# A change to a kernel

A Trainium2 kernel in raw Bass. Each change is traced through the code before it is run; then its result is given, and at the end why.

## The inputs

From the reference program:

~~~python
D_MODEL = 1024
BATCH = 1
SEQ = 1024
DEPTH = 1
CHUNK = 64
MEM_LEN = 256
CONV_WIDTH = D_MODEL // 2
CONV_K = 3
SB_HEADS = 8
SB_HEAD_DIM = 64
SB_WIDTH = SB_HEADS * SB_HEAD_DIM
MIX_WIDTH = CONV_WIDTH + SB_WIDTH
Q_BLOCK = 128
XA_HEADS = 4
XA_HEAD_DIM = D_MODEL // XA_HEADS
XA_WIDTH = XA_HEADS * XA_HEAD_DIM
N_EXPERTS = 32
TOP_K = 4
D_EXPERT = D_MODEL
SWIGLU_ALPHA = 1.702
SWIGLU_LIMIT = 7.0
MOE_BLOCK = 128
EPS = 1e-6
kernel_name = "hybrid_shortconv_stickbreaking_memxattn_moe"
_drawn_inputs = setup_inputs
def setup_inputs(seed: int = 0) -> dict:
    key = jax.random.key(seed)
    ks = jax.random.split(key, 24)
    f32 = jnp.float32
    L = DEPTH
    def nrm(k, shape, scale):
        return jax.random.normal(k, shape, f32) * scale
    def gain(k, shape):
        return 1.0 + 0.05 * jax.random.normal(k, shape, f32)
    return {
        "x": nrm(ks[0], (BATCH, SEQ, D_MODEL), 1.0),
        "mem": nrm(ks[1], (BATCH, MEM_LEN, D_MODEL), 1.0),
        "g_mix": gain(ks[2], (L, D_MODEL)),
        "w_in": nrm(ks[3], (L, D_MODEL, 3 * MIX_WIDTH), D_MODEL ** -0.5),
        "w_conv": nrm(ks[4], (L, CONV_K, CONV_WIDTH), CONV_K ** -0.5),
        "g_conv_out": gain(ks[5], (L, CONV_WIDTH)),
        "g_sb_out": gain(ks[6], (L, SB_WIDTH)),
        "w_out": nrm(ks[7], (L, MIX_WIDTH, D_MODEL), MIX_WIDTH ** -0.5),
        "g_xattn": gain(ks[8], (L, D_MODEL)),
        "g_mem": gain(ks[9], (L, D_MODEL)),
        "w_xq": nrm(ks[10], (L, D_MODEL, XA_WIDTH), D_MODEL ** -0.5),
        "w_xkv": nrm(ks[11], (L, D_MODEL, 2 * XA_WIDTH), D_MODEL ** -0.5),
        "w_xo": nrm(ks[12], (L, XA_WIDTH, D_MODEL), XA_WIDTH ** -0.5),
        "g_ffn": gain(ks[13], (L, D_MODEL)),
        "w_router": nrm(ks[14], (L, D_MODEL, N_EXPERTS), D_MODEL ** -0.5),
        "b_router": nrm(ks[15], (L, N_EXPERTS), 0.01),
        "w_gate_up": nrm(ks[16], (L, N_EXPERTS, D_MODEL, 2 * D_EXPERT), D_MODEL ** -0.5),
        "b_gate_up": nrm(ks[17], (L, N_EXPERTS, 2 * D_EXPERT), 0.01),
        "w_down": nrm(ks[18], (L, N_EXPERTS, D_EXPERT, D_MODEL), D_EXPERT ** -0.5),
        "b_down": nrm(ks[19], (L, N_EXPERTS, D_MODEL), 0.01),
        "g_final": gain(ks[20], (D_MODEL,)),
    }
def setup_inputs(seed=0):
    import zlib
    import numpy as np
    out = dict(_drawn_inputs(seed))
    spreads = {}
    factors = {'g_xattn': 4.876,
     'g_mem': 3.705,
     'b_router': 11.936,
     'b_gate_up': 33.683,
     'b_down': 39.054}
    for name, (base, spread) in spreads.items():
        noise = np.random.default_rng([zlib.crc32(name.encode()), seed]).standard_normal(out[name].shape)
        drawn = base * np.exp(spread * noise) if base else spread * noise
        out[name] = __import__('jax').numpy.asarray(drawn.astype(out[name].dtype))
    for name, factor in factors.items():
        out[name] = (out[name] * factor).astype(out[name].dtype)
    return out
~~~

## The kernel

This version passes the check below. Parts that the changes do not touch are left out, as marked.

~~~python
from contextlib import ExitStack
import concourse.bass as bass
from concourse import mybir
f32 = mybir.dt.float32
f32r = mybir.dt.float32r
bf16 = mybir.dt.bfloat16
i32 = mybir.dt.int32
u32 = mybir.dt.uint32
ALU = mybir.AluOpType
ACT = mybir.ActivationFunctionType
AX = mybir.AxisListType.X
P = 128
# ... lines 13 to 20 left out
NE, TOPK = 32, 4
# ... lines 22 to 27 left out
RAW = 4
UNIT = 2048
# ... lines 30 to 45 left out
class Ring:
    def __init__(self, nc, ctx, units):
        self.nc, self.units = nc, units
        self.raw = ctx.enter_context(nc.sbuf_tensor("w_raw", [P, RAW, UNIT], f32))
        self.ready = [ctx.enter_context(nc.semaphore(f"w_loaded{s}")) for s in range(RAW)]
        self.hi_done = ctx.enter_context(nc.semaphore("w_hi_done"))
        self.lo_done = ctx.enter_context(nc.semaphore("w_lo_done"))
    def load(self, sp, n):
        if n >= len(self.units):
            return
        if n >= RAW:
            sp.wait_ge(self.lo_done, n - RAW + 1)
        ap = self.units[n]
        dst = self.raw[:, n % RAW, :].rearrange("p (k c) -> p k c", k=ap.shape[1])
        sp.dma_start(dst, ap).then_inc(self.ready[n % RAW], 16)
    def hi(self, act, n, dst):
        act.wait_ge(self.ready[n % RAW], 16 * (n // RAW + 1))
        self.nc.scalar.copy(dst, self.raw[:, n % RAW, :]).then_inc(self.hi_done, 1)
    def lo(self, dve, n, hi, dst):
        dve.wait_ge(self.hi_done, n + 1)
        self.nc.vector.tensor_tensor(dst, self.raw[:, n % RAW, :], hi.bitcast(f32),
                                     ALU.subtract).then_inc(self.lo_done, 1)
# ... lines 68 to 71 left out
class RowNorm:
    def __init__(self, nc, ctx, name, src, ready, gain, gain_ready, ident, eps, banks, dest, hn_free=None, scratch=None):
# ... lines 74 to 81 left out
        self.sumsq_done, self.rms_done, self.inv_done, self.rows_done, self.turned, self.hi_done, \
            self.lo_done = [ctx.sem(f"{name}_{s}") for s in
# ... lines 84 to 108 left out
    def pe_turn(self, pe, t):
        pe.wait_ge(self.rows_done, t + 1)
        nb = len(self.banks)
        for q in range(2):
            n = 2 * t + q
            if n >= nb:
                pe.wait_ge(self.lo_done, n - nb + 1)
# ... lines 116 to 127 left out
    def dve_lo(self, dve, t):
        for q in range(2):
            hi, lo = self.dest(t, q)
            dve.wait_ge(self.hi_done, 2 * t + q + 1)
            self.nc.vector.tensor_tensor(lo, self.bank(t, q), hi.bitcast(f32),
                                         ALU.subtract).then_inc(self.lo_done, 1)
class Kit:
    pass
def constants(nc, ctx, k):
    def sb(name, shape, dt=f32):
        return ctx.enter_context(nc.sbuf_tensor(name, shape, dt))
# ... lines 139 to 142 left out
    made = ctx.enter_context(nc.semaphore("consts_made"))
# ... lines 144 to 155 left out
def stage_projections(nc, k, x, g_mix, w_conv):
    with Stage(nc) as ctx:
        def sb(name, shape, dt=f32):
            return ctx.enter_context(nc.sbuf_tensor(name, shape, dt))
# ... lines 160 to 162 left out
        w_hi, w_lo = sb("p_whi", [P, SL, UNIT], f32r), sb("p_wlo", [P, SL, UNIT], f32r)
# ... lines 164 to 201 left out
        with nc.Block() as block:
            @block.sync
            def _(sp):
                sp.dma_start(gain, gain_row(g_mix)).then_inc(g_in, 16)
                for t in range(TT):
# ... lines 207 to 210 left out
                    if t == 1:
# ... lines 212 to 215 left out
                        for n in range(RAW):
                            k.ring.load(sp, n)
                for n in range(RAW, 12 + RAW):
                    k.ring.load(sp, n)
                sp.wait_ge(wc_in, 48)
            @block.scalar
            def _(act):
# ... lines 223 to 227 left out
                for n in range(SL):
                    k.ring.hi(act, n, w_hi[:, n, :])
                g = 0
                for n in range(12):
# ... lines 232 to 245 left out
                    if n + SL < 12:
                        act.wait_ge(mm_done, unit_end[n])
                        k.ring.hi(act, n + SL, w_hi[:, n % SL, :])
            @block.vector
            def _(dve):
# ... lines 251 to 255 left out
                for n in range(SL):
                    k.ring.lo(dve, n, w_hi[:, n, :], w_lo[:, n, :])
                dve.wait_ge(wc_in, 48)
                g = steps = 0
                for n in range(12):
# ... lines 261 to 291 left out
                    if n + SL < 12:
                        k.ring.lo(dve, n + SL, w_hi[:, n % SL, :], w_lo[:, n % SL, :])
            @block.tensor
            def _(pe):
                for t in range(TT):
                    norm.pe_turn(pe, t)
                pe.wait_ge(norm.lo_done, 2 * TT)
                for g, (n, kind, f, th) in enumerate(groups):
                    if g == 0 or groups[g - 1][0] != n:
                        pe.wait_ge(k.ring.lo_done, n + 1)
# ... lines 302 to 316 left out
def stage_stick(nc, k):
    with Stage(nc) as ctx:
        def sb(name, shape, dt=f32):
            return ctx.enter_context(nc.sbuf_tensor(name, shape, dt))
# ... lines 321 to 335 left out
        NS, ZB = len(steps), 5
# ... lines 337 to 344 left out
        with nc.Block() as block:
            @block.gpsimd
            def _(pool):
                nc.gpsimd.memset(neg_ones[:, :], -1.0).then_inc(made, 1)
                nc.gpsimd.memset(mask[:, :], 0.0).then_inc(made, 1)
                pool.wait_ge(made, 2)
                nc.gpsimd.affine_select(out=neg_tri[:, :], in_=neg_ones[:, :], compare_op=ALU.is_ge, fill=0.0,
                                        base=0, pattern=[[-1, P]], channel_multiplier=1).then_inc(made, 1)
                nc.gpsimd.affine_select(out=mask[:, :], in_=mask[:, :], compare_op=ALU.is_ge, fill=-1e30,
                                        base=-1, pattern=[[1, P]], channel_multiplier=-1).then_inc(made, 1)
                for n, (pair, T, j, h, c0, first, final) in enumerate(steps):
                    if final:
                        continue
                    pool.wait_ge(sp_done, n + 1)
                    if n >= 4:
                        pool.wait_ge(cum_done, n - 1)
                    new, old = later[:, h, j % 2, :], later[:, h, (j + 1) % 2, :]
                    if first:
                        nc.gpsimd.tensor_copy(new[:, c0:N], S[:, n % 3, c0:N]).then_inc(later_done, 1)
                        continue
                    p0 = max(0, (j + 1) * P - T * N)
                    pool.wait_ge(later_done, later_count[n - 2])
                    nc.gpsimd.tensor_tensor(new[:, p0:N], old[:, p0:N], S[:, n % 3, p0:N], ALU.add
                                            ).then_inc(later_done, 1)
                    if p0 > c0:
                        nc.gpsimd.tensor_copy(new[:, c0:p0], S[:, n % 3, c0:p0]).then_inc(later_done, 1)
            @block.tensor
            def _(pe):
                pe.wait_ge(made, 4)
                for i in range(NS + 4):
                    if i < NS:
                        pair, T, j, h, c0, first, final = steps[i]
                        if i >= ZB:
                            pe.wait_ge(a_done, i - ZB + 1)
                        r = slice(64 * h, 64 * h + 64)
                        diag = j >= 4 * T
                        last = nc.tensor.matmul(z(i)[:, c0:N], k.k[r, pair, j * P:(j + 1) * P],
                                                k.q[r, pair, T * N + c0:(T + 1) * N], start=True, stop=True)
                        if diag:
                            last = nc.tensor.matmul(z(i)[:, c0:c0 + P], k.ident_bf[:, :], mask[:, :],
                                                    start=False, stop=True, skip_group_check=True)
                        last.then_inc(z_done, 1)
                    n = i - 3
                    if 0 <= n < NS:
                        pair, T, j, h, c0, first, final = steps[n]
                        pe.wait_ge(sp_done, n + 1)
                        last = nc.tensor.matmul(z(n)[:, c0:N], neg_tri[:, :], S[:, n % 3, c0:N], start=False,
                                                stop=True, skip_group_check=True)
                        if not first:
                            p0 = max(0, (j + 1) * P - T * N)
                            pe.wait_ge(later_done, later_count[n - 2])
                            last = nc.tensor.matmul(z(n)[:, p0:N], neg_ones[:, :], later[:, h, (j + 1) % 2, p0:N],
                                                    start=False, stop=True, skip_group_check=True)
                        last.then_inc(cum_done, 1)
                    n = i - 4
                    if 0 <= n < NS:
                        pair, T, j, h, c0, first, final = steps[n]
                        unit = pair * 2 + T
                        if first and unit >= 2:
                            pe.wait_ge(o_done, unit - 1)
                        pe.wait_ge(a_done, n + 1)
                        nc.tensor.matmul(ps[64 * h:64 * h + 64, o_bank(n), c0:N],
                                         k.v[:, j, (2 * pair + h) * HD:(2 * pair + h + 1) * HD],
                                         A[:, n % 3, c0:N], start=first, stop=final,
# ... lines 409 to 414 stand in the diff
                        act.wait_ge(z_done, i + 1)
                        if i >= 3:
                            act.wait_ge(l_done, i - 2)
                        nc.scalar.activation(E[:, i % 3, c0:N], z(i)[:, c0:N], ACT.Exp).then_inc(e_done, 1)
                    n = i - 1
                    if 0 <= n < NS:
                        c0 = steps[n][4]
                        act.wait_ge(cap_done, n + 1)
                        if n >= 3:
                            act.wait_ge(sp_done, n - 2)
                        nc.scalar.activation(L[:, n % 3, c0:N], E[:, n % 3, c0:N], ACT.Ln, bias=1.0
                                             ).then_inc(l_done, 1)
                    n = i - 4
                    if 0 <= n < NS:
                        c0 = steps[n][4]
                        act.wait_ge(cum_done, n + 1)
                        if n >= 3:
                            act.wait_ge(av_done, n - 2)
                        nc.scalar.activation(A[:, n % 3, c0:N], z(n)[:, c0:N], ACT.Exp).then_inc(a_done, 1)
            @block.vector
            def _(dve):
                for i in range(NS + 6):
                    if i < NS:
                        c0 = steps[i][4]
                        dve.wait_ge(e_done, i + 1)
                        nc.vector.tensor_scalar(E[:, i % 3, c0:N], E[:, i % 3, c0:N], 2.0 ** 60, None, ALU.min
                                                ).then_inc(cap_done, 1)
                    n = i - 1
                    if 0 <= n < NS:
                        c0 = steps[n][4]
                        dve.wait_ge(l_done, n + 1)
                        if n >= 3:
                            dve.wait_ge(cum_done, n - 2)
                            dve.wait_ge(later_done, max(1, later_count[n - 3]))
                        nc.vector.tensor_tensor(S[:, n % 3, c0:N], z(n)[:, c0:N], L[:, n % 3, c0:N], ALU.max
                                                ).then_inc(sp_done, 1)
                    n = i - 6
                    if 0 <= n < NS and steps[n][6] and steps[n][3] == 1:
                        pair, T = steps[n][0:2]
                        dve.wait_ge(av_done, n + 1)
                        nc.vector.tensor_copy(k.o[:, pair, T * N:(T + 1) * N], ps[:, o_bank(n), :]
                                              ).then_inc(o_done, 1)
def stage_mixer_norms(nc, k, g_conv, g_sb):
    with Stage(nc) as ctx:
        def sb(name, shape, dt=f32):
            return ctx.enter_context(nc.sbuf_tensor(name, shape, dt))
        def sem(name):
            return ctx.sem(name)
        ps = k.ps
        ones, blk = sb("mn_ones", [P, P]), sb("mn_blocks", [P, P])
        sq = sb("mn_sq", [P, 2, N])
        root, inv = sb("mn_root", [P, 2, N]), sb("mn_inv", [P, 2, N])
        out = sb("mn_out", [P, 2, N])
        gt = sb("mn_gain", [P, 8])
        made, g_in, sq_done, ss_done, root_done, inv_done, out_done, hi_done, lo_done = (
            sem("mn_" + s) for s in ("made", "g_in", "sq", "ss", "root", "inv", "out", "hi", "lo"))
        jobs = []
        for th in range(2):
            jobs.append(([(k.y, f) for f in range(4)], th, ones, CW, 0))
        for pair in range(4):
            for th in range(2):
# ... lines 476 to 482 left out
        with nc.Block() as block:
# ... lines 484 to 535 left out
            def _(dve):
                dve.wait_ge(g_in, 32)
                for ji, (tiles, th, _, _, base) in enumerate(jobs):
# ... lines 539 to 543 left out
                    for m, (src, f) in enumerate(tiles):
                        n = out_at[ji] + m
                        if n >= 2:
                            dve.wait_ge(lo_done, n - 1)
# ... lines 548 to 552 left out
                        nc.vector.tensor_tensor(k.act_lo[:, base + m, cols], out[:, n % 2, :],
                                                k.act_hi[:, base + m, cols].bitcast(f32), ALU.subtract
                                                ).then_inc(lo_done, 1)
def stage_memory(nc, k, mem, g_mem, first_unit):
    with Stage(nc) as ctx:
        def sb(name, shape, dt=f32):
            return ctx.enter_context(nc.sbuf_tensor(name, shape, dt))
# ... lines 560 to 563 left out
        w_hi, w_lo = sb("m_whi", [P, SL, UNIT], f32r), sb("m_wlo", [P, SL, UNIT], f32r)
# ... lines 565 to 572 left out
        with nc.Block() as block:
            @block.sync
            def _(sp):
# ... lines 576 to 578 left out
                for n in range(first_unit + RAW, first_unit + 8 + RAW):
                    k.ring.load(sp, n)
            @block.scalar
            def _(act):
# ... lines 583 to 587 left out
                for n in range(SL):
                    k.ring.hi(act, first_unit + n, w_hi[:, n, :])
                for n in range(8):
# ... lines 591 to 598 left out
                    if n + SL < 8:
                        k.ring.hi(act, first_unit + n + SL, w_hi[:, n % SL, :])
            @block.vector
            def _(dve):
# ... lines 603 to 607 left out
                for n in range(8):
                    if n >= SL:
                        dve.wait_ge(mm_done, 2 * (n - SL) + 2)
                    k.ring.lo(dve, first_unit + n, w_hi[:, n % SL, :], w_lo[:, n % SL, :])
            @block.tensor
            def _(pe):
                for t in range(2):
                    norm.pe_turn(pe, t)
                pe.wait_ge(norm.lo_done, 4)
                for n in range(8):
                    pe.wait_ge(k.ring.lo_done, first_unit + n + 1)
# ... lines 619 to 633 left out
def stage_residual(nc, k, name, x_from, x_to, gain_ap, first_unit, router=None):
    with Stage(nc) as ctx:
        def sb(nm, shape, dt=f32):
            return ctx.enter_context(nc.sbuf_tensor(f"{name}_{nm}", shape, dt))
# ... lines 638 to 640 left out
        w_hi, w_lo = sb("whi", [P, 4, UNIT], f32r), sb("wlo", [P, 4, UNIT], f32r)
# ... lines 642 to 659 left out
        with nc.Block() as block:
            @block.sync
            def _(sp):
# ... lines 663 to 668 left out
                for n in range(first_unit + RAW, first_unit + 4 + RAW):
                    k.ring.load(sp, n)
# ... lines 671 to 687 left out
            def _(act):
                for n in range(4):
                    k.ring.hi(act, first_unit + n, w_hi[:, n, :])
                for t in range(TT + 1):
# ... lines 692 to 695 left out
                    elif t:
                        for q in range(2):
# ... lines 698 to 700 left out
                            nc.scalar.copy(ht[:, (t - 1) % 2, 4 * q:4 * q + 4, :], norm.bank(t - 1, q)
                                           ).then_inc(norm.lo_done, 1)
            @block.vector
            def _(dve):
                for n in range(4):
                    k.ring.lo(dve, first_unit + n, w_hi[:, n, :], w_lo[:, n, :])
# ... lines 707 to 725 left out
            def _(pe):
                pe.wait_ge(k.ring.lo_done, first_unit + 4)
                for t in range(TT + 2):
# ... lines 729 to 742 left out
                    if router is not None and t >= 2:
                        if t == 2:
                            pe.wait_ge(r_in, 32)
                        pe.wait_ge(norm.lo_done, 2 * (t - 1))
# ... lines 747 to 750 left out
def stage_cross(nc, k, first_unit):
    with Stage(nc) as ctx:
        def sb(nm, shape, dt=f32):
            return ctx.enter_context(nc.sbuf_tensor(f"x_{nm}", shape, dt))
# ... lines 755 to 758 left out
        w_hi, w_lo = sb("whi", [P, SL, UNIT], f32r), sb("wlo", [P, SL, UNIT], f32r)
# ... lines 760 to 763 left out
        mm_done, evac, sc_done, max_done, nm_done, exp_done, inv_done, p_done, turned, pt_done, o_done, \
            hi_done, lo_done = (sem(s) for s in ("mm", "evac", "sc", "max", "nm", "exp", "inv", "p", "turned",
# ... lines 766 to 769 left out
        with nc.Block() as block:
            @block.sync
            def _(sp):
                for n in range(first_unit + RAW, first_unit + 4 + RAW):
                    k.ring.load(sp, n)
            @block.scalar
            def _(act):
                for n in range(SL):
                    k.ring.hi(act, first_unit + n, w_hi[:, n, :])
                for n in range(4):
# ... lines 780 to 784 left out
                    if n + SL < 4:
                        k.ring.hi(act, first_unit + n + SL, w_hi[:, n % SL, :])
# ... lines 787 to 814 left out
            def _(dve):
                for n in range(4):
                    if n >= SL:
                        dve.wait_ge(mm_done, 4 * (n - SL + 1))
                    k.ring.lo(dve, first_unit + n, w_hi[:, n % SL, :], w_lo[:, n % SL, :])
                for i in range(NSX + 2):
# ... lines 821 to 832 left out
                    if 0 <= n < NSX and n % 4 == 3:
                        u = n // 4
                        h, th = u // 2, u % 2
                        for d in range(2):
# ... lines 837 to 839 left out
                            nc.vector.tensor_tensor(k.act_lo[:, 2 * h + d, c], ps[:, g % 4, :],
                                                    k.act_hi[:, 2 * h + d, c].bitcast(f32), ALU.subtract
                                                    ).then_inc(lo_done, 1)
            @block.tensor
            def _(pe):
                for n in range(4):
                    pe.wait_ge(k.ring.lo_done, first_unit + n + 1)
# ... lines 847 to 858 left out
                for i in range(NSX + 2):
# ... lines 860 to 877 left out
                    if 0 <= n < NSX and n % 4 == 3:
# ... lines 879 to 881 left out
                        for d in range(2):
                            g = 2 * u + d
                            if g >= 4:
                                pe.wait_ge(lo_done, g - 3)
# ... lines 886 to 890 left out
def stage_routing(nc, k):
    with Stage(nc) as ctx:
        def sb(nm, shape, dt=f32):
            return ctx.enter_context(nc.sbuf_tensor(f"r_{nm}", shape, dt))
# ... lines 895 to 1035 left out
                step(V.tensor_scalar(fields[:, 3:4], t32[:, 0:1], float(NBLK - 1), None, ALU.add))
                step(V.tensor_copy(fields[:, 4:5], end_i[:, NE - 1:NE]))
                step(V.tensor_scalar(fields[:, 5:6], end_b[:, NE - 1:NE], -1.0, float(USED), ALU.mult, ALU.add))
                step(V.tensor_copy(fi[:, :], fields[:, :]), "fields")
                dve.wait_ge(mm_done, 3)
                step(V.memset(k.rows[:, USED:NBLK + 1], 0))
                step(V.tensor_copy(k.rows[:, 0:USED], ps[:, 2, 0:USED]))
                dve.wait_ge(mm_done, 4)
                step(V.tensor_copy(k.sel[:, :], ps[0:3 * NE, 3, 0:P]))
            @block.tensor
            def _(pe):
                pe.wait_ge(made, 7)
                pe.wait_ge(v, marks["member"])
                m = member[:, :, :].rearrange("p t e -> p (t e)")
                nc.tensor.matmul(ps[:, 0, 0:TT * NE], upper[:, :], m, start=True, stop=True).then_inc(mm_done, 1)
                nc.tensor.matmul(ps[:, 1, 0:TT * NE], ones[:, :], m, start=True, stop=True).then_inc(mm_done, 1)
                pe.wait_ge(v, marks["in_blk"])
                for q in range(Q):
                    last = nc.tensor.matmul(ps[:, 2, 0:64], in_off[:, q, :], in_blk[:, q, :], start=(q == 0),
                                            stop=(q == Q - 1))
                last.then_inc(mm_done, 1)
                pe.wait_ge(v, marks["ie3"])
                nc.tensor.transpose(ps[0:3 * NE, 3, 0:P], ie3[:, :, :].rearrange("p a e -> p (a e)"), k.ident[:, :]
                                    ).then_inc(mm_done, 1)
            @block.scalar
            def _(act):
                act.wait_ge(v, marks["rel"])
                nc.scalar.activation(ex[:, :, :], rel[:, :, :], ACT.Exp).then_inc(ex_done, 1)
            @block.sync
            def _(sp):
                sp.wait_ge(v, marks["fields"])
                sp.dma_start(k.table_dram, fi[:, :]).then_inc(table_io, 16)
                sp.wait_ge(table_io, 16)
                sp.dma_start(k.table[0:1, :], k.table_dram.rearrange("(o i) f -> o (i f)", o=1)).then_inc(table_io, 16)
                sp.wait_ge(table_io, 32)
def split_biases(nc, bias, b_gate_up, b_down):
    with Stage(nc) as ctx:
        def sb(nm, dt):
            return ctx.enter_context(nc.sbuf_tensor(f"b_{nm}", [NE, 3 * D], dt))
        left, part = sb("left", f32), sb("part", bf16)
        b_in, step = (ctx.sem(f"b_{s}") for s in ("in", "step"))
        with nc.Block() as block:
            @block.sync
            def _(sp):
                sp.dma_start(left[:, 0:2 * D], b_gate_up[0]).then_inc(b_in, 16)
                sp.dma_start(left[:, 2 * D:3 * D], b_down[0]).then_inc(b_in, 16)
            @block.vector
            def _(dve):
                dve.wait_ge(b_in, 32)
                for p in range(3):
                    if p:
                        dve.wait_ge(step, 3 * p)
                    nc.vector.tensor_copy(part[:, :], left[:, :]).then_inc(step, 1)
                    dve.wait_ge(step, 3 * p + 1)
                    nc.vector.tensor_copy(bias[NE * p:NE * (p + 1), :], part[:, :]).then_inc(step, 1)
                    nc.vector.tensor_tensor(left[:, :], left[:, :], part[:, :], ALU.subtract).then_inc(step, 1)
E_FIELD, TWO_FIELD, B0_FIELD, B1_FIELD, N_FIELD, REST_FIELD = range(6)
def stage_experts(nc, k, w_gate_up, b_gate_up, w_down, b_down):
    with Stage(nc) as ctx:
        def sb(nm, shape, dt=f32):
            return ctx.enter_context(nc.sbuf_tensor(f"e_{nm}", shape, dt))
# ... lines 1097 to 1106 stand in the diff
        xg = sb("xg", [P, 2, D])
        ridx = sb("ridx", [P, 2], i32)
        y = sb("y", [P, 2, D])
        gt, up, sg = sb("gt", [P, 2, 2, 256]), sb("up", [P, 2, 2, 256]), sb("sg", [P, 2, 2, 256])
        sel = sb("sel", [3 * NE, P], bf16)
        zero = sb("zero", [P, D])
        zeroed, zero_made = sem("zeroed"), sem("zero_made")
        sp_passed, act_passed, pool_passed = sem("sp_passed"), sem("act_passed"), sem("pool_passed")
        w_in = [sem(f"w_in{s}") for s in range(NR)]
        hi_done, lo_done, chunk_done, up_free, y_free = (sem(s) for s in ("w_hi", "w_lo", "chunk", "up_free", "y_free"))
        g_done, u_done, sg_done, t_done, a_done = (sem(s) for s in ("gate", "up", "sigmoid", "prod", "act"))
        at_turned, at_hi, at_lo = sem("at_turned"), sem("at_hi"), sem("at_lo")
        x_in, ridx_done, xt_turned, xt_hi, xt_lo = (sem(s) for s in ("x_in", "ridx", "xt_turned", "xt_hi", "xt_lo"))
# ... lines 1120 to 1127 stand in the diff
            h = u % 2
            w = w_gate_up[0, bass.ds(e, 1)] if u < 8 else w_down[0, bass.ds(e, 1)]
            c = (u // 2) if u < 8 else (u - 8) // 2
            return w.rearrange("o (k p) n -> (o p) k n", p=P)[:, 4 * h:4 * h + 4, c * N:(c + 1) * N]
        def load(sp, e, u):
            sp.dma_start(raw(u).rearrange("p (k c) -> p k c", k=4), weights(e, u)).then_inc(w_in[u % NR], 16)
# ... lines 1134 to 1140 stand in the diff
            nc.vector.tensor_tensor(w_lo[:, u % NS, :], raw(u), w_hi[:, u % NS, :].bitcast(f32), ALU.subtract
                                    ).then_inc(lo_done, 1)
        def x_bank(q):
            return ps[:, 6 + q % 2, :].rearrange("p (k b c) -> p k b c", k=2, b=2)
        def a_bank(c):
            return ps[:, 4 + c % 2, :].rearrange("p (k b c) -> p k b c", k=2, b=2)
        def x_hi_part(act, j, q):
            act.wait_ge(xt_turned, 4 * j + q + 1)
            nc.scalar.copy(x_hi[:, 2 * q:2 * q + 2, :, :], x_bank(q)).then_inc(xt_hi, 1)
        def x_lo_part(dve, j, q):
            dve.wait_ge(xt_hi, 4 * j + q + 1)
            nc.vector.tensor_tensor(x_lo[:, 2 * q:2 * q + 2, :, :], x_bank(q),
                                    x_hi[:, 2 * q:2 * q + 2, :, :].bitcast(f32), ALU.subtract).then_inc(xt_lo, 1)
        def a_hi_part(act, i, c):
            act.wait_ge(at_turned, 4 * i + c + 1)
            nc.scalar.copy(a_hi[:, 2 * c:2 * c + 2, :, :], a_bank(c)).then_inc(at_hi, 1)
        def a_lo_part(dve, i, c):
            dve.wait_ge(at_hi, 4 * i + c + 1)
            nc.vector.tensor_tensor(a_lo[:, 2 * c:2 * c + 2, :, :], a_bank(c),
                                    a_hi[:, 2 * c:2 * c + 2, :, :].bitcast(f32), ALU.subtract).then_inc(at_lo, 1)
        def x_turn(pe, j, q):
            if q == 0:
                pe.wait_ge(x_in, 32 * (j + 1))
            pe.wait_ge(xt_lo, 4 * j + q + 1)
            for kk in range(2):
                for b in range(2):
                    c = (2 * q + kk) * P
                    last = nc.tensor.transpose(x_bank(q)[:, kk, b, :], xg[:, b, c:c + P], k.ident[:, :])
            last.then_inc(xt_turned, 1)
        def fetch_rows(pool, j):
            b0 = field(pool, j, B0_FIELD, NBLK - 2)
            nc.gpsimd.tensor_copy(ridx[:, :], k.rows[:, bass.ds(b0, 2)]).then_inc(ridx_done, 1)
            pool.wait_ge(ridx_done, j + 1)
            pool.sem_inc(pool_passed, 1)
            for b in range(2):
                nc.gpsimd.indirect_dma_start(
                    out=xg[:, b, :], out_offset=None, in_=k.h_rows,
                    in_offset=bass.IndirectOffsetOnAxis(ap=ridx[:, b:b + 1], axis=0)).then_inc(x_in, 16)
        def part_products(pe, c, b, ks, start, stop_bias):
            src_hi, src_lo = (x_hi, x_lo) if c < 4 else (a_hi, a_lo)
            out = ps[:, 2 * (c % 2) + b, :]
            for kk in ks:
                u = 2 * c + kk // 4
                cols = slice((kk % 4) * N, (kk % 4 + 1) * N)
                last = mm3(nc, out, src_hi[:, kk, b, :], src_lo[:, kk, b, :], w_hi[:, u % NS, cols],
                           w_lo[:, u % NS, cols], start and kk == ks[0], False)
            if stop_bias:
                last = nc.tensor.matmul(out, sel[:, :], bias[:, c * N:(c + 1) * N], start=False, stop=True)
            return last
        with nc.Block() as block:
            @block.sync
            def _(sp):
                e0 = field(sp, 0, E_FIELD, NE - 1)
                for u in range(NR):
                    load(sp, e0, u)
                sp.wait_ge(zero_made, 1)
                rest = sp.value_load(k.table[0:1, REST_FIELD:REST_FIELD + 1], min_val=1, max_val=USED - 1)
                with sp.Fori(0, rest) as b:
                    sp.dma_start(k.y_rows[bass.ds((USED - 1) - b, 1)].rearrange("o p n -> (o p) n"), zero[:, :]).then_inc(zeroed, 16)
                items = sp.value_load(k.table[0:1, N_FIELD:N_FIELD + 1], min_val=1, max_val=48)
                with sp.Fori(0, items) as i:
                    e = field(sp, i, E_FIELD, NE - 1)
                    e_next = field(sp, i + 1, E_FIELD, NE - 1)
                    for u in range(NU):
# ... lines 1205 to 1212 stand in the diff
            @block.gpsimd
            def _(pool):
                nc.gpsimd.memset(zero[:, :], 0.0).then_inc(zero_made, 1)
                fetch_rows(pool, 0)
                items = pool.value_load(k.table[0:1, N_FIELD:N_FIELD + 1], min_val=1, max_val=48)
                with pool.Fori(0, items) as i:
                    pool.wait_ge(xt_turned, 4 * i + 4)
                    fetch_rows(pool, i + 1)
                    for c in range(4):
                        pool.wait_ge(sg_done, 4 * i + c + 1)
                        pool.wait_ge(t_done, 4 * i + c + 1)
                        nc.gpsimd.tensor_tensor(gt[:, c % 2, :, :], up[:, c % 2, :, :], sg[:, c % 2, :, :], ALU.mult
                                                ).then_inc(a_done, 1)
                pool.wait_ge(x_in, items * 32 + 32)
# ... lines 1227 to 1256 stand in the diff
                            act.wait_ge(y_stored, 32 * i)
                        nc.scalar.copy(y[:, :, (c - 4) * N:(c - 3) * N], pgu(c)).then_inc(y_free, 1)
                        if c == 5:
                            act.wait_ge(y_free, 2 * i + 4)
                            b0 = field(act, i, B0_FIELD, NBLK - 2)
                            b1 = field(act, i, B1_FIELD, NBLK - 1)
                            act.dma_start(k.y_rows[bass.ds(b0, 1)].rearrange("o p n -> (o p) n"), y[:, 0, :]
# ... lines 1264 to 1271 stand in the diff
            def _(dve):
                V = nc.vector
# ... lines 1274 to 1283 stand in the diff
                        n = 4 * i + c + 1
                        dve.wait_ge(chunk_done, 6 * i + c + 1)
                        bank = pgu(c)
                        V.tensor_scalar(gt[:, c % 2, :, :], bank[:, :, 0:N:2], LIMIT, None, ALU.min).then_inc(g_done, 1)
                        V.tensor_scalar(up[:, c % 2, :, :], bank[:, :, 1:N:2], LIMIT, -LIMIT, ALU.min, ALU.max
                                        ).then_inc(up_free, 1)
                        dve.wait_ge(up_free, n)
# ... lines 1291 to 1315 stand in the diff
                    x_turn(pe, 0, q)
                items = pe.value_load(k.table[0:1, N_FIELD:N_FIELD + 1], min_val=1, max_val=48)
                with pe.Fori(0, items) as i:
                    two = field(pe, i, TWO_FIELD, 1)
                    def products(c, ks, start, stop):
                        with pe.If(two > 0):
                            part_products(pe, c, 1, ks, start, stop)
                        return part_products(pe, c, 0, ks, start, stop)
                    def act_turn(c):
                        pe.wait_ge(a_done, 4 * i + c + 1)
                        if c >= 2:
                            pe.wait_ge(at_lo, 4 * i + c - 1)
                        for kk in range(2):
                            for b in range(2):
                                last = nc.tensor.transpose(a_bank(c)[:, kk, b, :], gt[:, c % 2, b, kk * P:(kk + 1) * P],
                                                           k.ident[:, :])
                        last.then_inc(at_turned, 1)
                    def parts_ready(u):
                        pe.wait_ge(lo_done, NU * i + u + 1)
                    for c in range(4):
                        if c == 0:
                            pe.wait_ge(xt_lo, 4 * i + 6)
                            pe.wait_ge(sel_done, i + 1)
                        if c < 2:
                            pe.wait_ge(y_free, 2 * i + c + 1)
                        else:
                            pe.wait_ge(up_free, 4 * i + c - 1)
                        parts_ready(2 * c + 1)
                        products(c, list(range(KT)), True, True).then_inc(chunk_done, 1)
                        if c >= 1:
                            act_turn(c - 1)
                    x_turn(pe, i + 1, 0)
                    x_turn(pe, i + 1, 1)
                    pe.wait_ge(up_free, 4 * i + 3)
                    pe.wait_ge(at_lo, 4 * i + 3)
                    parts_ready(9)
                    products(4, list(range(6)), True, False)
                    act_turn(3)
                    x_turn(pe, i + 1, 2)
                    x_turn(pe, i + 1, 3)
                    pe.wait_ge(up_free, 4 * i + 4)
                    parts_ready(10)
                    products(5, list(range(4)), True, False)
                    pe.wait_ge(at_lo, 4 * i + 4)
                    products(4, [6, 7], False, True).then_inc(chunk_done, 1)
                    parts_ready(11)
                    products(5, [4, 5, 6, 7], False, True).then_inc(chunk_done, 1)
def stage_combine(nc, k, x_from, g_final, out):
    with Stage(nc) as ctx:
        def sb(nm, shape, dt=f32):
            return ctx.enter_context(nc.sbuf_tensor(f"c_{nm}", shape, dt))
        def sem(nm):
            return ctx.sem(f"c_{nm}")
        GB, XB = 8, 3
        got = sb("got", [P, GB, D])
        xt, gain, junk, stat = sb("xt", [P, XB, D]), sb("gain", [P, D]), sb("junk", [P, D]), sb("stat", [P, 3, TT])
        row_in = [sem(f"row_in{i}") for i in range(GB)]
        x_in = [sem(f"x_in{i}") for i in range(XB)]
        g_in, added, sumsq, root, inv, scaled = (sem(s) for s in ("g_in", "added", "sumsq", "root", "inv", "scaled"))
        stored = [sem(f"stored{i}") for i in range(XB)]
        Q = TT * TOPK
        with nc.Block() as block:
# ... lines 1378 to 1434 left out
def program(nc, x, mem, g_mix, w_in, w_conv, g_conv_out, g_sb_out, w_out, g_xattn, g_mem, w_xq, w_xkv, w_xo,
# ... lines 1436 to 1443 left out
    w_in_units = cols(w_in, 3 * D)
# ... lines 1445 to 1451 left out
    with ExitStack() as ctx:
        def sb(scope, name, shape, dt=f32):
            return scope.enter_context(nc.sbuf_tensor(name, shape, dt))
# ... lines 1455 to 1461 left out
        k.ring = Ring(nc, ctx, units)
# ... lines 1463 to 1488 left out
_INS = ["x", "mem", "g_mix", "w_in", "w_conv", "g_conv_out", "g_sb_out", "w_out", "g_xattn", "g_mem", "w_xq", "w_xkv",
# ... lines 1490 to 1510 left out
~~~

## The check

Each version is built for the chip and then run in the instruction-level simulator with its race detector on. The run must end, and the outputs must be finite and agree with the reference within bounds. A version can fail by a data race, a semaphore race, a deadlock, NaN or inf, wrong values, a read of memory that it has not written, or a refusal by the build. The simulator fills memory that was never written with NaN and refuses most reads of bytes that still belong to an earlier tile.

## Change 1, to the kernel above

~~~diff
--- before.py
+++ after.py
@@ -409,6 +409,7 @@
                                          skip_group_check=True).then_inc(av_done, 1)
             @block.scalar
             def _(act):
+                nc.scalar.preload_act_table_set("natural_log_exp_and_others")
                 for i in range(NS + 4):
                     if i < NS:
                         c0 = steps[i][4]
@@ -1097,10 +1098,9 @@
         def sem(nm):
             return ctx.sem(f"e_{nm}")
         ps = k.ps
-        NR, NS, NU = 6, 4, 12
+        NR, NS, NU = RAW, 6, 12
         bias = sb("bias", [3 * NE, 3 * D], bf16)
         split_biases(nc, bias, b_gate_up, b_down)
-        raw2 = sb("raw2", [P, 2, UNIT])
         w_hi, w_lo = sb("whi", [P, NS, UNIT], f32r), sb("wlo", [P, NS, UNIT], f32r)
         x_hi, x_lo = sb("xhi", [P, KT, 2, P], f32r), sb("xlo", [P, KT, 2, P], f32r)
         a_hi, a_lo = sb("ahi", [P, KT, 2, P], f32r), sb("alo", [P, KT, 2, P], f32r)
@@ -1120,8 +1120,7 @@
         y_done, sel_done = sem("y"), sem("sel")
         y_stored = sem("y_stored")
         def raw(u):
-            s = u % NR
-            return k.ring.raw[:, s, :] if s < RAW else raw2[:, s - RAW, :]
+            return k.ring.raw[:, u % NR, :]
         def field(eng, i, f, top):
             return eng.value_load(k.table[0:1, bass.ds(i * 8 + f, 1)], min_val=0, max_val=top)
         def weights(e, u):
@@ -1134,7 +1133,7 @@
         def pgu(c):
             return ps[:, 2 * (c % 2):2 * (c % 2) + 2, :]
         def split_hi(act, i, u):
-            act.wait_ge(w_in[u % NR], 16 * (2 * i + u // NR + 1))
+            act.wait_ge(w_in[u % NR], 16 * (NU // NR * i + u // NR + 1))
             nc.scalar.copy(w_hi[:, u % NS, :], raw(u)).then_inc(hi_done, 1)
         def split_lo(dve, i, u):
             dve.wait_ge(hi_done, NU * i + u + 1)
@@ -1205,8 +1204,12 @@
                         sp.wait_ge(lo_done, NU * i + u + 1)
                         v_ = u + NR
                         load(sp, e if v_ < NU else e_next, v_ % NU)
+                e_past = field(sp, items, E_FIELD, NE - 1)
+                for u in range(NR, NS):
+                    sp.wait_ge(lo_done, NU * items + u - NR + 1)
+                    load(sp, e_past, u)
                 for s in range(NR):
-                    sp.wait_ge(w_in[s], items * 32 + 16)
+                    sp.wait_ge(w_in[s], items * (16 * (NU // NR)) + (32 if s < NS - NR else 16))
                     sp.sem_inc(sp_passed, 1)
                 sp.wait_ge(zeroed, rest * 16)
                 sp.sem_inc(sp_passed, 1)
@@ -1227,30 +1230,30 @@
                 pool.sem_inc(pool_passed, 1)
             @block.scalar
             def _(act):
-                for q in range(4):
-                    x_hi_part(act, 0, q)
+                nc.scalar.preload_act_table_set("sigmoid_and_others")
                 for u in range(NS):
                     split_hi(act, 0, u)
+                    if u == 1:
+                        for q in range(4):
+                            x_hi_part(act, 0, q)
                 items = act.value_load(k.table[0:1, N_FIELD:N_FIELD + 1], min_val=1, max_val=48)
                 with act.Fori(0, items) as i:
                     for c in range(4):
                         act.wait_ge(g_done, 4 * i + c + 1)
                         nc.scalar.activation(sg[:, c % 2, :, :], gt[:, c % 2, :, :], ACT.Sigmoid, scale=ALPHA
                                              ).then_inc(sg_done, 1)
-                        if c < 3:
-                            for u in (2 * c + 4, 2 * c + 5):
-                                act.wait_ge(chunk_done, 6 * i + c + 1)
-                                split_hi(act, i, u)
                         if c >= 1:
                             a_hi_part(act, i, c - 1)
+                        if c < 3:
+                            split_hi(act, i, 2 * c + 6)
+                            split_hi(act, i, 2 * c + 7)
                     x_hi_part(act, i + 1, 0)
                     x_hi_part(act, i + 1, 1)
-                    act.wait_ge(chunk_done, 6 * i + 4)
-                    split_hi(act, i, 10)
+                    split_hi(act, i, 12)
                     a_hi_part(act, i, 3)
                     x_hi_part(act, i + 1, 2)
                     x_hi_part(act, i + 1, 3)
-                    split_hi(act, i, 11)
+                    split_hi(act, i, 13)
                     for c in (4, 5):
                         act.wait_ge(chunk_done, 6 * i + c + 1)
                         if c == 4:
@@ -1264,8 +1267,8 @@
                                           ).then_inc(y_stored, 16)
                             act.dma_start(k.y_rows[bass.ds(b1, 1)].rearrange("o p n -> (o p) n"), y[:, 1, :]
                                           ).then_inc(y_stored, 16)
-                        split_hi(act, i, 2 * c + 4)
-                        split_hi(act, i, 2 * c + 5)
+                        split_hi(act, i, 2 * c + 6)
+                        split_hi(act, i, 2 * c + 7)
                 act.wait_ge(y_stored, items * 32)
                 act.sem_inc(act_passed, 1)
             @block.vector
@@ -1274,10 +1277,11 @@
                 V.memset(ps[:, 0:4, :], 0.0).then_inc(y_free, 2)
                 V.memset(ps[:, 6:8, :], 0.0).then_inc(xt_lo, 2)
                 V.tensor_copy(sel[:, :], k.sel[:, 0:1].broadcast_to((3 * NE, P))).then_inc(sel_done, 1)
-                for q in range(4):
-                    x_lo_part(dve, 0, q)
                 for u in range(NS):
                     split_lo(dve, 0, u)
+                    if u == 1:
+                        for q in range(4):
+                            x_lo_part(dve, 0, q)
                 items = dve.value_load(k.table[0:1, N_FIELD:N_FIELD + 1], min_val=1, max_val=48)
                 with dve.Fori(0, items) as i:
                     for c in range(4):
@@ -1291,25 +1295,25 @@
                         dve.wait_ge(g_done, n)
                         V.scalar_tensor_tensor(out=up[:, c % 2, :, :], in0=up[:, c % 2, :, :], scalar=1.0,
                                                in1=gt[:, c % 2, :, :], op0=ALU.add, op1=ALU.mult).then_inc(t_done, 1)
-                        if c < 3:
-                            split_lo(dve, i, 2 * c + 4)
-                            split_lo(dve, i, 2 * c + 5)
                         if c >= 1:
                             a_lo_part(dve, i, c - 1)
+                        if c < 3:
+                            split_lo(dve, i, 2 * c + 6)
+                            split_lo(dve, i, 2 * c + 7)
                     x_lo_part(dve, i + 1, 0)
                     x_lo_part(dve, i + 1, 1)
-                    split_lo(dve, i, 10)
+                    split_lo(dve, i, 12)
                     a_lo_part(dve, i, 3)
                     x_lo_part(dve, i + 1, 2)
                     x_lo_part(dve, i + 1, 3)
-                    split_lo(dve, i, 11)
+                    split_lo(dve, i, 13)
                     for c in (4, 5):
                         dve.wait_ge(chunk_done, 6 * i + c + 1)
                         if c == 5:
                             V.tensor_copy(sel[:, :], k.sel[:, bass.ds(i + 1, 1)].broadcast_to((3 * NE, P))
                                           ).then_inc(sel_done, 1)
-                        split_lo(dve, i, 2 * c + 4)
-                        split_lo(dve, i, 2 * c + 5)
+                        split_lo(dve, i, 2 * c + 6)
+                        split_lo(dve, i, 2 * c + 7)
             @block.tensor
             def _(pe):
                 for q in range(4):
~~~

### Trace

1. The diff in its order.
 - `stage_stick`, scalar: adds `preload_act_table_set("natural_log_exp_and_others")`.
 - `stage_experts`: `NR, NS` go from 6, 4 to RAW=4, 6. `raw2` is dropped, and `w_hi`/`w_lo` grow to six slots.
 - `raw(u)` becomes `k.ring.raw[:, u % NR, :]`.
 - `split_hi` waits on `16 * (NU // NR * i + u // NR + 1)`.
 - sync: two loads after the loop, and new final `w_in` thresholds.
 - scalar: a sigmoid preload; x parts moved behind u=1; units per trip 6..17 instead of 4..15; two `chunk_done` waits removed; `a_hi_part` ahead of the splits.
 - vector: the same reordering.

2. Preloads. Does the set hold what follows? `stage_stick` on scalar runs `ACT.Exp` and `ACT.Ln`. The Trainium skill's page on ScalarE activation LUTs lists `natural_log_exp_and_others` as holding both. Experts run `ACT.Sigmoid` and `copy`; `sigmoid_and_others` has sigmoid, and copy is filler in every set. Neither call touches a tensor or a semaphore. That the builder has this method cannot be read from the printed lines, so a small risk stays.

3. Space. `raw2` frees 2*2048*4 = 16384 bytes per partition, and four more w slots take 32768, so growth is 16384. The expert stage as printed, in KiB: ring raw 32, w parts 96, x parts 16, a parts 16, xg 8, y 8, gt/up/sg 12, zero 4, bias 6, sel 0.25, which is about 198.3. The SBUF page gives about 208 usable. Persistent tensors (`ident`, `table`, `rows`, `sel` and others) are in left-out lines, so the full total cannot be formed. The ones named are of a few hundred bytes to 4 KiB. It probably fits.

4. Load counts against split counts. SP loads units 0..3, then per trip `v_ = u + NR` gives twelve more: 4 + 12*items. ACT splits 0..5, then 6..17 per trip: 6 + 12*items. The two missing units come from `for u in range(NR, NS)`: u=4 waits `lo_done` 12*items+1 and fills slot 0; u=5 waits +2 and fills slot 1. Slot 0 then last held unit 12*items+0, whose lo is count 12*items+1. Correct.

5. `w_in` values. Global unit 12i+u is load number (12i+u)//4+1 = 3i+u//4+1 of its slot, since 12 is a multiple of 4. Unit 5 in the prologue waits 32 on `w_in[1]`, the second load there. Unit 17 at i=0: slot 1, 16*5 = 80; slot 1 got units 1, 5, 9, 13, 17, the fifth load. Final sums: 3*items+1 loads per slot, plus one for s<2; the code asks `48*items + 32` or `+16`. They match.
 Can a wait be met early by a later load? The next load of a slot waits for the `lo_done` of its unit, which follows `hi_done`, which followed the full `w_in`. One DMA per semaphore is in flight.

6. Expert index. Unit 16 of trip i is unit 4 of trip i+1; SP loads it in trip i+1 at u=0 with `e`, since `v_=4 < NU`. Units 12..15 load at u=8..11 with `e_next`. After the last trip `e_past` reads table entry `items`, which `e_next` already read on the last trip, so the index is no further out.

7. Are the removed `chunk_done` waits still covered? Unit 2c+6 goes into slot 2c%6, last holding unit 2c of chunk c. ACT waits `g_done, 4*i+c+1` just before; DVE raises that after `dve.wait_ge(chunk_done, 6 * i + c + 1)`. So PE has finished chunk c. For c=0: units 6, 7 into slots 0, 1, after chunk 0. For c=2: 10, 11 into slots 4, 5, after chunk 2.
 Units 12, 13 reuse slots 0, 1 from units 6, 7 of chunk 3; the `g_done` of c=3 implies `chunk_done` 6i+4. Units 14, 15 replace 8, 9 behind `chunk_done` 6i+5, and 16, 17 replace 10, 11 behind 6i+6. Chunks 4 and 5 interleave, yet chunk 4's increment rides on its `[6, 7]` product, the last reader of unit 9, and the tensor page states that matmuls complete in program order. The branch for b=1 is issued before b=0, so it is covered too.
 The DVE reads of the old `w_hi` slot precede `lo_done`, which PE awaited before the product. `w_lo` writes follow `hi_done` of the same unit, hence the same chain.

8. Prologue cycle? ACT: hi 0, 1, then x parts 0..3, then hi 2..5. DVE has the same order. PE's `x_turn(pe, 0, q)` needs `x_in` from Pool and `xt_lo` q+1; the memset supplies 2, and q=2 needs x_lo part 0. No x part depends on units above 1. Units 4, 5 need lo 0, 1, plus SP past `zero_made`, which Pool raises first. It runs through.

9. Trip cycle? PE chunk 0, 1, 2 need `lo_done` 2, 4, 6: prologue. Chunk 3 needs 8: units 6, 7 split at c=0, loaded after lo 2, 3. At c=1 ACT does `a_hi_part(0)` before splitting 8, 9: it needs `act_turn(0)`, issued behind product 1, needing `a_done` 1 only. At c=2 `a_hi_part(1)` needs `act_turn(1)` behind product 2. At c=3 `a_hi_part(2)` needs `act_turn(2)` behind product 3, whose units came at c=0, and `at_lo` 4i+1 from c=1. Products 4 and 5 need counts 10, 11, 12: split at c=1 and c=2.
 Unit 12 is loaded after lo 8, unit 13 after lo 9; unit 12 sits ahead of `a_hi_part(3)` on ACT but waits for nothing later. Units 16, 17 need lo 12, 13, done earlier in the trip, and SP in its next trip or past its loop. The loops are per engine (`sp.Fori`, `act.Fori`), with counts as the only ties seen. No cycle.

10. Moved PSUM reads. `a_lo_part(c-1)` reads bank 4+(c-1)%2 after `at_hi`; PE next writes that bank at `act_turn(c+1)`, behind `at_lo` 4i+c, i.e. that very part. Act_turn(0), (1) of the next trip follow PE's waits on `at_lo` 4i+3 and 4i+4. x banks 6, 7 keep `xt_lo`.
 `gt` slot c%2 is rewritten after `chunk_done` of c, which PE raises after `act_turn(c-2)`. Unchanged in effect.

11. `sp_passed` gets five increments instead of seven; no line in the stage waits on it.

12. Weighing. No ordering or count fault was found. Remaining risks are the preload call's name and the unseen persistent space. The riskiest new access is the split of unit 2c+6 into its slot without a direct `chunk_done` wait; `act.wait_ge(g_done, 4 * i + c + 1)` closes it. The version is expected to pass.

Verdict before the run: it passes the check (chance of passing: 86 in 100).

### Result

The version passed the check.

## Why change 1 passed

A near version deadlocked:

~~~text
DeadlockException: Deadlock detected!
simulate(): machine quiescent with 8 timeline(s) still parked — deadlock:
  The program has branches, so an instruction said to be still to come may never run.
  Core 0: ACT is stuck at I-9254 (TensorCopy, kernel.py:1137): e_w_in0 (Sem214) is 1552 and must be >= 1568. Everything found on this core that adds to it has run; SP I-8925 (DMACopy, kernel.py:1132) is the last in program order.
[cut]
~~~

From that version to this one:

~~~diff
--- before.py
+++ after.py
@@ -1205,6 +1205,10 @@
                         v_ = u + NR
                         load(sp, e if v_ < NU else e_next, v_ % NU)
+                e_past = field(sp, items, E_FIELD, NE - 1)
+                for u in range(NR, NS):
+                    sp.wait_ge(lo_done, NU * items + u - NR + 1)
+                    load(sp, e_past, u)
                 for s in range(NR):
-                    sp.wait_ge(w_in[s], items * (16 * (NU // NR)) + 16)
+                    sp.wait_ge(w_in[s], items * (16 * (NU // NR)) + (32 if s < NS - NR else 16))
                     sp.sem_inc(sp_passed, 1)
                 sp.wait_ge(zeroed, rest * 16)
~~~

The fragile place is the new lead of six split slots over four load slots. ACT and DVE split units 0 to 5 before the loop and 6 to 17 on each trip, which is 12 × items + 6 units. SP loads four before its loop and twelve per trip, which is 12 × items + 4. The last trip therefore splits units 16 and 17, which no loop trip loads. They are loaded by `for u in range(NR, NS):` with `load(sp, e_past, u)`, each after the `lo_done` that frees its raw slot.

The near version lacks those lines, and its message fits this count. Each `w_in` semaphore ends at 16 × (3 × items + 1). A value of 1552 gives items = 32. Unit 16 of the last trip, i = 31, needs 16 × (3 × 31 + 4 + 1) = 1568. ACT parks in `split_hi` on `e_w_in0`, one load short, and the message says every increment found has run.

The final waits change with the loads: slots 0 and 1 expect `+ 32`, slots 2 and 3 `+ 16`. The deciding rule is a count taken from the code: each raw slot needs at least as many loads as splits (here the two are equal; the kernel before the change loads two units more than it splits). The passing run shows only the simulator's result; a chip was not run.

The trace in hindsight. The forecast was right. Step 4 decided it: "6 + 12*items" splits against "4 + 12*items" loads, with "The two missing units come from `for u in range(NR, NS)`". Step 5 then matched the final thresholds, and its formula reproduces the 1568 of the near version's message. Step 3 left the space total open, and steps 2 and 12 left the preload call's name open; the passing run settles both, since the build accepted the version. The space sum of step 3 used `KT` and `D`, whose defining lines are left out.

To carry over. When a change lets the consumer of a software pipeline run further ahead across a loop's end than its loader, count loads and uses per slot over prologue, all trips and tail; the extra uses of the last trip need their own loads, which the final waits here count too.
